# A change to a kernel

A Trainium2 kernel in Tile. Each change is traced through the code before it is run; then its result is given, and at the end why.

## The inputs

From the reference program:

~~~python
D_MODEL = 1024
BATCH = 1
SEQ = 512
DEPTH = 2
HEAD_DIM = 64
CONV_CH = 256
CONV_WIDTH = 3
HGRN_HEADS = 4
HGRN_DK = 64
HGRN_DV = 64
HGRN_QK = HGRN_HEADS * HGRN_DK
HGRN_WIDTH = HGRN_HEADS * HGRN_DV
CHUNK = 64
FOX_HEADS = 8
FOX_WIDTH = FOX_HEADS * HEAD_DIM
Q_BLOCK = 128
MIX_WIDTH = CONV_CH + HGRN_WIDTH + FOX_WIDTH
MIX_IN_SIZES = (CONV_CH, CONV_CH, CONV_CH,
                HGRN_QK, HGRN_QK, HGRN_WIDTH, HGRN_WIDTH,
                FOX_WIDTH, FOX_WIDTH, FOX_WIDTH, FOX_HEADS)
MIX_IN = sum(MIX_IN_SIZES)
D_FF = 2816
EPS = 1e-6
MASK_VALUE = -1e30
kernel_name = "hybrid_parallel_conv_hgrn2_fox_macaron"
_drawn_inputs = setup_inputs
def setup_inputs(seed: int = 0) -> dict:
    key = jax.random.key(seed)
    ks = jax.random.split(key, 17)
    nrm = jax.random.normal
    f32 = jnp.float32
    return {
        "x": nrm(ks[0], (BATCH, SEQ, D_MODEL), f32),
        "ffn1_norm": 1.0 + 0.02 * nrm(ks[1], (DEPTH, D_MODEL), f32),
        "ffn1_w_in": nrm(ks[2], (DEPTH, D_MODEL, 2 * D_FF), f32) * D_MODEL ** -0.5,
        "ffn1_w_out": nrm(ks[3], (DEPTH, D_FF, D_MODEL), f32) * D_FF ** -0.5,
        "mix_norm": 1.0 + 0.02 * nrm(ks[4], (DEPTH, D_MODEL), f32),
        "w_mix_in": nrm(ks[5], (DEPTH, D_MODEL, MIX_IN), f32) * D_MODEL ** -0.5,
        "conv_w": nrm(ks[6], (DEPTH, CONV_WIDTH, CONV_CH), f32) * CONV_WIDTH ** -0.5,
        "hgrn_lb_logits": nrm(ks[7], (DEPTH, HGRN_QK), f32),
        "hgrn_out_gain": 1.0 + 0.02 * nrm(ks[8], (DEPTH, HGRN_DV), f32),
        "fox_q_gain": 1.0 + 0.02 * nrm(ks[9], (DEPTH, HEAD_DIM), f32),
        "fox_k_gain": 1.0 + 0.02 * nrm(ks[10], (DEPTH, HEAD_DIM), f32),
        "fox_f_bias": 2.0 + 0.5 * nrm(ks[11], (DEPTH, FOX_HEADS), f32),
        "w_mix_out": nrm(ks[12], (DEPTH, MIX_WIDTH, D_MODEL), f32) * MIX_WIDTH ** -0.5,
        "ffn2_norm": 1.0 + 0.02 * nrm(ks[13], (DEPTH, D_MODEL), f32),
        "ffn2_w_in": nrm(ks[14], (DEPTH, D_MODEL, 2 * D_FF), f32) * D_MODEL ** -0.5,
        "ffn2_w_out": nrm(ks[15], (DEPTH, D_FF, D_MODEL), f32) * D_FF ** -0.5,
    }
def setup_inputs(seed=0):
    import zlib
    import numpy as np
    out = dict(_drawn_inputs(seed))
    spreads = {}
    factors = {'ffn1_norm': 3.086,
     'hgrn_out_gain': 6.995,
     'fox_q_gain': 8.0,
     'fox_k_gain': 8.0,
     'ffn2_norm': 5.439}
    for name, (base, spread) in spreads.items():
        noise = np.random.default_rng([zlib.crc32(name.encode()), seed]).standard_normal(out[name].shape)
        drawn = base * np.exp(spread * noise) if base else spread * noise
        out[name] = __import__('jax').numpy.asarray(drawn.astype(out[name].dtype))
    for name, factor in factors.items():
        out[name] = (out[name] * factor).astype(out[name].dtype)
    return out
~~~

## The kernel

This version passes the check below. Parts that the changes do not touch are left out, as marked.

~~~python
from contextlib import ExitStack
import concourse.bass as bass
import concourse.tile as tile
from concourse import mybir
from concourse._compat import with_exitstack
from concourse.masks import make_identity
F32 = mybir.dt.float32
F32R = mybir.dt.float32r
BF16 = mybir.dt.bfloat16
U8 = mybir.dt.uint8
I32 = mybir.dt.int32
AF = mybir.ActivationFunctionType
# ... lines 13 to 15 left out
SILU = "silu_and_others"
NOSYNC = mybir.DependencyInfo(mybir.DependencyClass.NoSync, mybir.DependencyReason.DATA)
BANKS = {"mm": 3, "sc": 2, "pt": 2, "po": 1}
LOOK, LAG = 3, 1
P = 128
T = 512
D = 1024
DEPTH = 2
KD = D // P
FF = 2816
NFF = FF // P
CHUNKS = ((0, 8), (8, 8), (16, 6))
# ... lines 28 to 33 stand in the diff
CH = 64
NCH = T // CH
HD = 64
NH = 8
C_X, C_B, C_C, H_Q, H_F, H_I, H_G = (256 * i for i in range(7))
F_Q, F_K, F_V, F_F = 1792, 2304, 2816, 3328
NEGATIVE = ("P1", "P7", "P4")
SUM = {
    "P2": (1, 0), "P1": (0, 0), "P5": (0, 0), "P6": (0, 0), "P7": (0, 1), "P3": (1, 1), "P4": (0, 0),
}
def plan(covered):
    into = lambda c: [
        ("I", f, p) for f in range(max(covered, c[0]), c[0] + c[1], 2) for p in ORDER_IN
    ]
    outof = lambda c: [("O", (c, g), p) for p in ORDER_OUT for g in range(2)]
    seq = into(CHUNKS[0])
    for c, pattern in ((0, "IIIIO" + "IIO" * 11 + "IOIO"), (1, "IIIIO" + "IOIIO" * 5 + "IOIOO")):
        ii, oo = iter(into(CHUNKS[c + 1])), iter(outof(c))
        seq += [next(ii if k == "I" else oo) for k in pattern]
        assert next(ii, None) is None and next(oo, None) is None
    at = {s: n for n, s in enumerate(seq)}
    N = len(seq)
    todo, lives, loose = {n: [] for n in range(-1, N)}, [], []
    def when(n, rank, *what):
        todo[max(n, -1)].append((rank, what))
    def between(a, b, *what):
        loose.append((max(a, 0), max(b, 0), what))
# ... lines 61 to 67 left out
    for u in dict.fromkeys((k, w) for k, w, _ in seq):
        kind, w = u
        split = {p: at[kind, w, p] - LEAD for p in ORDER_IN}
        begin = {0: split["P1"] - AHEAD_LOAD, 1: split["P2"] - AHEAD_LOAD, 3: split["P4"] - AHEAD_LOAD}
# ... lines 72 to 103 left out
    for c in range(2):
        n0 = {p: at["O", (c, 0), p] for p in ORDER_OUT}
        last = at["I", CHUNKS[c + 1][0] + (4, 2)[c], "P4"] - 1
# ... lines 107 to 115 left out
    for a, b, what in sorted(loose, key=lambda x: (x[1], x[0])):
# ... lines 117 to 127 left out
class Trunk:
    def __init__(self, ctx, tc):
# ... lines 130 to 132 left out
        self.const = ctx.enter_context(tc.tile_pool(name="const", bufs=1))
        self.res = ctx.enter_context(tc.tile_pool(name="res", bufs=1))
        self.wp = ctx.enter_context(tc.tile_pool(name="wp", bufs=1))
        self.ps = ctx.enter_context(
            tc.tile_pool(name="ps", bufs=1, space=bass.MemoryType.PSUM)
# ... lines 138 to 140 left out
        self.ones_mean = self.const.tile([P, P], F32, tag="ones_mean", name="ones_mean")
        nc.vector.memset(self.ones_mean, 1.0 / D)
        self.epsc = self.const.tile([P, 1], F32, tag="epsc", name="epsc")
        nc.vector.memset(self.epsc, EPS)
        self.xT = self.res.tile([P, KD, T], F32, tag="xT", name="xT")
        self.xh, self.xl = [None] * KD, [None] * KD
        self.uid = 0
        self.ntog = 0
        self.tab, self.tab_users = None, []
        self.chain = {}
    def build_consts(self, scratch):
# ... lines 152 to 172 left out
        pt = scratch(I32)[:, :P]
        nc.gpsimd.iota(ft, pattern=[[1, P]], base=0, channel_multiplier=0)
        nc.gpsimd.iota(pt, pattern=[[0, P]], base=0, channel_multiplier=1)
# ... lines 176 to 180 left out
        nc.vector.tensor_tensor(x, ft, pt, op=ALU.bitwise_xor)
# ... lines 182 to 192 left out
        nc.vector.tensor_scalar(self.maskb, later, scalar1=-1e30, scalar2=None, op0=ALU.mult)
        nc.vector.tensor_tensor(self.utri[:, :P], ftf, ptf, op=ALU.is_ge)
        of = scratch(F32)[:, P:]
        nc.vector.memset(of, 1.0)
        nc.vector.tensor_copy(self.utri[:, P:], of)
    def n(self, s):
        self.uid += 1
        return f"{s}_{self.uid}"
    def bank(self, tag):
        return self.ps.tile([P, T], F32, tag=tag, name=self.n(tag), bufs=BANKS[tag])
    def next4(self):
        self.ntog += 1
        return [self.bank(t) for t in (("mm", "mm", "mm", "po"), ("sc", "sc", "pt", "pt"))[self.ntog % 2]]
    def table(self, name):
        p = self.nc.scalar.preload_act_table_set(name)
        for user in self.tab_users:
            self.tc.add_manual_dep(p.ins, user, NOSYNC, reason="table order")
        self.tab_users = []
        self.tab = p.ins.name
    def act(self, out, in_, func, **kw):
        i = self.nc.scalar.activation(out, in_, func, **kw)
        if self.tab is not None:
            self.tc.add_manual_dep(i.ins, self.tab, NOSYNC, reason="table order")
        self.tab_users.append(i.ins.name)
        return i
    def follow(self, engine, i):
# ... lines 219 to 225 stand in the diff
        s3 = st[:, : kk * c].rearrange("p (k c) -> p k c", k=kk)
        at = 0
        for ap in parts:
# ... lines 229 to 239 stand in the diff
        hh, ll = (hl[:, a + skew : a + skew + n] for a in (0, 1024))
        w = n // pieces
        for c in range(0, n, w):
# ... lines 243 to 249 stand in the diff
    def mm3(self, acc, ah, al, bh, bl, first, last, parted=False, keep=False):
        nc = self.nc
        n = bh.shape[-1]
        for c in (slice(0, n // 2), slice(n // 2, n)) if parted else (slice(0, n),):
            i = nc.tensor.matmul(
                acc[:, c], ah, bh[:, c], start=first and c.start == 0, stop=False,
                skip_group_check=True,
            )
            if keep:
                self.follow("p", i)
        nc.tensor.matmul(acc, ah, bl, start=False, stop=False, skip_group_check=True)
        i = nc.tensor.matmul(acc, al, bh, start=False, stop=last, skip_group_check=True)
        if keep:
            self.follow("p", i)
# ... lines 264 to 270 stand in the diff
            if callable(mid) and k == nk - 2:
# ... lines 272 to 279 stand in the diff
                if end
                else [(job, j) for j in range(kk) for job in jobs]
            )
# ... lines 283 to 295 stand in the diff
            yield
    def xact(self, k):
        return self.xh[k], self.xl[k]
    def begin_norm(self, gain_ap):
        nc = self.nc
        self.gain = self.const.tile([P, KD], F32, tag="gain", name=self.n("gain"), bufs=2)
        nc.sync.dma_start(self.gain, gain_ap.rearrange("(k p) -> p k", p=P))
        self.sqacc = None
    def norm_part(self, j, pool, xj=None, part=None):
        nc = self.nc
        if xj is None:
            xj = self.xT[:, j, :]
        if part != 1:
            x2 = self.res.tile([P, 2, T], F32R, tag=f"x{j}", name=self.n("x2"))
            self.xh[j], self.xl[j] = x2[:, 0, :], x2[:, 1, :]
            a = nc.scalar.activation(self.xh[j], xj, AF.Copy, scale=self.gain[:, j : j + 1])
            b = nc.vector.scalar_tensor_tensor(
                out=self.xl[j], in0=xj, scalar=self.gain[:, j : j + 1], in1=self.xh[j],
                op0=ALU.mult, op1=ALU.subtract,
            )
        if part == 0:
            self.follow("a", a)
            self.follow("v", b)
            return
        if j == 0:
            self.sqacc = self.res.tile([P, T], F32, tag="sqa", name=self.n("sqa"))
            nc.scalar.activation(self.sqacc, xj, AF.Square)
# ... lines 323 to 358 stand in the diff
            last = out is not None
            self.ntog += 1
            if last:
                xs = self.turn_x()
            for dg in range(2):
                banks = self.next4()
                def parts(k, kk, dg=dg):
                    r = slice((f0 + k) * P, (f0 + k + kk) * P)
                    return [w_out[r, dg * 512 : (dg + 1) * 512]]
                spans = [slice(c, c + P) for c in (0, 128, 256, 384)]
                self.stream(
                    [
                        (bk, slice(0, T), c) if last else (bk, c, None)
                        for bk, c in zip(banks, spans)
                    ],
                    parts, lambda k: (self.hh[k // 2][:, k % 2, :], self.hl[k // 2][:, k % 2, :]), nf,
                )
                if last:
                    for i in range(4):
                        o = self.xo[dg * 4 + i]
                        nc.vector.scalar_tensor_tensor(
                            out=o, in0=banks[i], scalar=0.5, in1=xs[dg * 4 + i],
                            op0=ALU.mult, op1=ALU.add,
                        )
                        nc.sync.dma_start(out[0, spans[i], dg * T : (dg + 1) * T], o)
                    continue
                for i in range(4):
                    j = dg * 4 + i
                    xj = self.xT[:, j, :]
                    nc.vector.scalar_tensor_tensor(
                        out=xj, in0=banks[i], scalar=0.5, in1=xj,
                        op0=ALU.mult, op1=ALU.add,
# ... lines 391 to 446 stand in the diff
                [P, 4, T // 2], F32, tag=f"r{('0123', '4512')[c][2 * a + b]}", name=self.n("hq")
            )
        return self.hq[c, a, b]
    def hidden(self, out, g, u, other):
        if other:
            return self.nc.vector.scalar_tensor_tensor(
# ... lines 453 to 495 stand in the diff
            return (
                nc.scalar.activation(hi, src, AF.Copy, scale=-1.0),
                nc.vector.scalar_tensor_tensor(
                    out=lo, in0=src, scalar=-1.0, in1=hi, op0=ALU.mult, op1=ALU.subtract
# ... lines 500 to 506 stand in the diff
        A, V, G, S = (lambda i, e=e: self.follow(e, i) for e in "avgs")
        raw, sums, parts, mov = {}, {}, {}, {}
        def src(u, q):
            kind, w = u
            if kind == "I":
                r, c, v = (q % 2) * 512, (q // 2) * FF + w * P, w_in
            else:
                r, c, v = (CHUNKS[w[0]][0] + 4 * (q % 2)) * P, (q // 2) * 512 + w[1] * 256, w_out
            return v[r : r + 512, c : c + 2 * P].rearrange("(k p) c -> p k c", p=P)
        def load(u, q, tag):
            raw[u, q] = t = self.res.tile([P, 4, 2 * P], F32, tag=f"x{tag}", name=self.n("w"))
            S(nc.sync.dma_start(t, src(u, q)))
        def add(u, q, q2):
            G(nc.gpsimd.dma_start(raw[u, q], src(u, q2), accum_op=ALU.add))
        def total(u, name):
            q = lambda i: raw[u, i]
            if name == "S2" and u[0] == "I":
                sums[u] = fp.tile([P, 4, 2 * P], F32, tag="S", name=self.n("S"), bufs=2)
            t, a, b, op = {
                "S1": lambda: (q(2), q(2), q(3), ALU.add),
                "S2": lambda: (sums.get(u, q(2)), q(2), q(0), ALU.add),
                "S3": lambda: (q(0), sums[u], q(3), ALU.subtract),
                "S4": lambda: (q(1), q(1), sums[u], ALU.add),
            }[name]()
            V(nc.vector.tensor_tensor(t, a, b, op=op))
        def prepare(kind, w, p):
            u = kind, w
            t = {
                "P1": lambda: raw[u, 0], "P2": lambda: raw[u, 1], "P5": lambda: raw[u, 2],
                "P6": lambda: sums[u] if kind == "I" else raw[u, 2], "P7": lambda: raw[u, 0],
                "P3": lambda: raw[u, 1] if kind == "I" else raw[u, 2], "P4": lambda: raw[u, 3],
            }[p]()
            src = t.rearrange("p k c -> p (k c)")
            hl = self.wp.tile([P, 2 * 1024 + 64], F32R, tag="hl", name=self.n("hl"), bufs=3)
            hi, lo = (hl[:, a + SKEW_HELD : a + SKEW_HELD + 1024] for a in (0, 1024))
            A(nc.scalar.copy(hi, src))
            parts[u, p] = [a.rearrange("p (k c) -> p k c", k=4) for a in (hi, lo)]
            return lambda: V(nc.vector.tensor_sub(lo, src, hi))
        def moving(c, p):
            hi, lo = (
                fp.tile([P, 4, H], F32R, tag=f"m{w}", name=self.n("m"), bufs=2) for w in "hl"
# ... lines 548 to 554 left out
        def add_second(u):
            G(nc.gpsimd.dma_start(raw[u, 1], sums[u], accum_op=ALU.add))
        do = {
            "load": load, "add": add, "adds": add_second, "total": total, "moving": moving,
            "hidden": total_hidden,
        }
        def product(u, p, bank, start, stop, parted):
            hi, lo = parts.pop((u, p))
            xh, xl = self.xc[p] if u[0] == "I" else mov[u[1][0], p]
            for i in range(2):
                acc, c = bank[:, i * H : (i + 1) * H], slice(i * P, (i + 1) * P)
                for k in range(4):
                    self.mm3(
                        acc, hi[:, k, c], lo[:, k, c], xh[:, k, :], xl[:, k, :],
                        start and i == 0 and k == 0, stop and i == 1 and k == 3,
                        parted and i == 0 and k == 0, True,
                    )
        tmp = lambda tag: fp.tile([P, T], F32, tag=tag, name=self.n(tag), bufs=2)
        pair = lambda t: t.rearrange("p (i t) -> p i t", i=2)
        tags = {0: (0, 3), 1: (5, 1), 2: (4, 2)}
        self.hh, self.hl = [], []
        names = (("mm", "mm", "mm", "po"), ("sc", "sc", "pt", "pt"))
        def run(n):
            for name, args in steps[n]:
                do[name](*args)
        u = seq[0][:2]
        for q in (2, 0, 3, 1):
            raw[u, q] = t = fp.tile(
                [P, 4, 2 * P], F32, tag=("mh", "ml")[q % 2], name=self.n("w"), bufs=2
            )
# ... lines 585 to 602 stand in the diff
            k = {"P2": "c", "P5": "b", "P3": "b"}.get(p, "a")
            if p in new:
                work[u, k] = bank(kind)
            acc = work[u, k]
            product(u, p, acc, p in new, p in ("P2", "P3", "P4"), n == 0)
            rest = prepare(*seq[n + LEAD]) if n + LEAD < len(seq) else None
            if kind == "O":
                c, g = w
                for r, b, f in {
                    "P2": ((0, 0, -0.5),), "P1": ((0, 0, -0.5),), "P5": ((1, 1, -0.5),),
                    "P6": ((0, 1, -0.5),), "P7": ((1, 1, 0.5),), "P3": ((0, 1, 0.5),),
                    "P4": ((1, 0, 0.5),),
                }[p]:
                    xs = self.xT[:, 4 * r + 2 * g : 4 * r + 2 * g + 2, b * H : (b + 1) * H]
                    V(nc.vector.scalar_tensor_tensor(
                        out=xs, in0=pair(acc), scalar=f, in1=xs, op0=ALU.mult, op1=ALU.add
                    ))
            elif p == "P1":
                work[u, "g1"] = g1 = tmp("g1")
                A(nc.scalar.activation(g1, acc, AF.Copy, scale=-1.0))
            elif p == "P2":
                g1 = work[u, "g1"]
                V(nc.vector.tensor_sub(g1, g1, acc))
                A(self.act(g1, g1, AF.Silu))
            elif p == "P6":
                work[u, "g2"] = g2 = tmp("g2")
                A(nc.scalar.activation(g2, acc, AF.Copy, scale=-1.0))
            elif p == "P5":
                work[u, "u2"] = u2 = tmp("u2")
                A(nc.scalar.activation(u2, acc, AF.Copy, scale=-1.0))
            elif p == "P7":
                u2 = work[u, "u2"]
                V(nc.vector.tensor_add(u2, u2, acc))
            elif p == "P3":
                g2 = work[u, "g2"]
                V(nc.vector.tensor_add(g2, g2, acc))
                A(self.act(g2, g2, AF.Silu))
            else:
                g1, g2, u2 = (work[u, x] for x in ("g1", "g2", "u2"))
                c = next(i for i, (f0, nf) in enumerate(CHUNKS) if f0 <= w < f0 + nf)
                if c < 2:
                    a, k = divmod(w - CHUNKS[c][0], 4)
                    for b, g, v in ((1, g2, u2), (0, g1, acc)):
                        V(self.hidden(
                            self.quarter(fp, c, a, b)[:, k : k + 2, :], pair(g), pair(v), a != b
                        ))
                else:
                    q = (w - CHUNKS[c][0]) // 2
                    y = fp.tile([P, 2, T], F32, tag="S", name=self.n("y"), bufs=2)
                    V(nc.vector.tensor_mul(y[:, :, H:], pair(g2), pair(u2)))
                    V(nc.vector.tensor_mul(y[:, :, :H], pair(g1), pair(acc)))
                    hh, hl = (
                        fp.tile([P, 2, T], F32R, tag=f"r{t}", name=self.n("hh")) for t in tags[q]
                    )
                    self.hh.append(hh)
                    self.hl.append(hl)
            if rest is not None:
                rest()
            if kind == "I" and p == "P4" and w >= CHUNKS[2][0]:
# ... lines 662 to 668 stand in the diff
        def take(*shape):
            nonlocal used
            n = shape[0] * (shape[1] if len(shape) > 1 else 1)
            t = scratch[:, used : used + n]
            used += n
            return t.rearrange("p (l r) -> p l r", r=2) if len(shape) > 1 else t
        lg = take(DEPTH, 2)
        nc.sync.dma_start(lg, logits.rearrange("l (r p) -> p l r", p=P))
        m = take(2)
        nc.vector.tensor_copy(m, lg[:, 0, :])
# ... lines 679 to 683 left out
        self.act(e, e, AF.Exp)
# ... lines 685 to 691 left out
        self.lb = self.const.tile([P, DEPTH, 2], F32, tag="lb", name="lb")
        self.lb1 = self.const.tile([P, DEPTH, 2], F32, tag="lb1", name="lb1")
        cum = take(2)
        nc.vector.tensor_copy(cum, e[:, 0, :])
        for l in range(DEPTH):
# ... lines 697 to 700 left out
            nc.vector.tensor_scalar(
                self.lb[:, l, :], d, scalar1=0.0, scalar2=1.0, op0=ALU.max, op1=ALU.min
            )
            nc.vector.tensor_scalar(
                self.lb1[:, l, :], self.lb[:, l, :], scalar1=-1.0, scalar2=1.0,
                op0=ALU.mult, op1=ALU.add,
            )
        one = take(DEPTH, 2)
        nc.vector.tensor_scalar(
            one, self.lb1, scalar1=0.0, scalar2=-1e30, op0=ALU.is_equal, op1=ALU.mult
        )
        nc.vector.tensor_scalar(
            self.lb1, self.lb1, scalar1=2.0**-40, scalar2=None, op0=ALU.max
# ... lines 714 to 720 stand in the diff
        with tc.tile_pool(name=self.n("mix"), bufs=1) as mp:
            col = lambda name, n: mp.tile([P, n], F32, tag=name, name=self.n(name))
            pair = lambda p, tag, dt=F32: [
                p.tile([P, T], dt, tag=f"{tag}{i}", name=self.n(tag)) for i in range(2)
            ]
            self.yh = pair(mp, "cyh", F32R) + [None, None]
            self.yl = [None] * 4
            self.mp = mp
            og, qkg, fb, cw = col("og", 1), col("qkg", 1), col("fb", NH), col("cw", 6)
            as_col = lambda v: v.rearrange("(p o) -> p o", o=1)
            for h in range(2):
                nc.gpsimd.dma_start(og[64 * h : 64 * h + 64, :], as_col(out_gain))
            nc.gpsimd.dma_start(qkg[:64, :], as_col(q_gain))
            nc.gpsimd.dma_start(qkg[64:, :], as_col(k_gain))
            nc.vector.tensor_scalar(qkg[:64, :], qkg[:64, :], scalar1=HD**-0.5, scalar2=None, op0=ALU.mult)
            nc.gpsimd.dma_start(fb, f_bias.partition_broadcast(P))
            for i in range(3):
                nc.gpsimd.dma_start(
                    cw[:, 2 * i : 2 * i + 2], conv_w[i].rearrange("(c p) -> p c", p=P)
                )
            def cols(*spans):
                return lambda k, kk: [w[k * P : (k + kk) * P, a : a + n] for a, n in spans]
            def features_steps(spans, banks, mid=None):
                bs = [self.bank(t) for t in banks]
                yield from self.stream_steps(
                    [(b, c, None) for b, c in zip(bs, FM2)], cols(*spans), self.xact, KD, mid
                )
                return bs
            def features(*args):
                g = features_steps(*args)
                while True:
                    try:
                        next(g)
                    except StopIteration as e:
                        return e.value
            def tokens(a, banks=("mm", "mm")):
                bs = [self.bank(t) for t in banks]
                jobs = []
                for i in range(4):
                    acc = bs[i // 2][:, 256 * (i % 2) : 256 * (i % 2) + 256]
                    jobs.append((acc, slice(0, 256), TOK[i]) + ((False,) if i % 2 else ()))
                yield from self.stream_steps(jobs, cols((a, 256)), self.xact, KD)
                return bs
# ... lines 764 to 769 stand in the diff
                for i in range(2):
                    nc.vector.tensor_mul(z[i], bz[i], inv)
                for i in range(2):
                    nc.vector.tensor_mul(sg[i], bg[i], inv)
                self.table(SILU)
                for i in range(2):
                    self.act(sg[i], sg[i], AF.Silu)
                self.table(LNEXP)
                ib = self.bank("pt")
                for i in range(4):
                    nc.tensor.matmul(
                        ib[:, i : i + 1], inv[0:1, TOK[i]], self.ones_r[0:1, 0:1],
# ... lines 782 to 785 left out
                nc.vector.scalar_tensor_tensor(
                    out=self.inv2, in0=self.invc, scalar=1.0 / HD, in1=self.invc,
                    op0=ALU.mult, op1=ALU.mult,
# ... lines 789 to 791 left out
                for i in range(2):
                    nc.vector.tensor_mul(q[i], bq[i], inv)
# ... lines 794 to 812 left out
                run = [self.hgrn(l, pr, hp, z[pr], q[pr], q2[pr], v, sg[pr], og) for pr in range(2)]
# ... lines 814 to 829 left out
            with tc.tile_pool(name=self.n("at"), bufs=1) as ap_:
# ... lines 831 to 851 left out
                order = [2, 3, 4, 5, 0, 1, 6, 7]
                def rows(k0, a, n):
# ... lines 854 to 856 left out
                def act(k0):
                    return lambda k: (self.yh[order[k0 + k]], self.yl[order[k0 + k]])
                def add(j, bank):
                    nc.vector.tensor_add(self.xT[:, j, :], bank, self.xT[:, j, :])
                def most():
                    for dg in range(4):
                        banks = [self.bank("mm") for _ in range(2)]
# ... lines 864 to 872 left out
                for dg in range(2):
                    banks = self.next4()
# ... lines 875 to 890 left out
        nc.scalar.activation(y, u, AF.Copy, scale=tap(2))
# ... lines 892 to 908 left out
    def hgrn(self, l, pr, hp, z, q, q2, v, sg, og):
# ... lines 910 to 912 left out
        lb, lb1 = self.lb[:, l, pr : pr + 1], self.lb1[:, l, pr : pr + 1]
# ... lines 914 to 927 left out
        self.act(k, t, AF.Exp, bias=lb1)
# ... lines 929 to 974 left out
        A = own("A", [P, 2, 4, P])
        A8 = A.rearrange("p h i t -> p (h i) t")
        for lev in range(7):
# ... lines 978 to 980 left out
            if lev < 2:
# ... lines 982 to 997 left out
                else:
                    m = self.lmask[:, 0, 1::2].unsqueeze(1).to_broadcast([P, 8, P // 2])
                    nc.vector.copy_predicated(A8[:, :, 1::2], m, d.to_broadcast([P, 8, P // 2]))
                    S2 = own("lk", [P, NCH - 1, P])
# ... lines 1002 to 1050 left out
        o, sq, r, t = tmp(), tmp(), tmp(), tmp()
# ... lines 1052 to 1055 left out
        nc.tensor.matmul(mb, self.ones_blk, sq, start=True, stop=True)
        self.act(r, mb, AF.Ln, bias=self.epsc)
        self.act(r, r, AF.Exp, scale=-0.5)
# ... lines 1059 to 1071 left out
        self.act(a, a, AF.Ln, bias=1.0)
# ... lines 1073 to 1090 left out
    def fox_qkv(self, mp, hf, tokens, half):
        nc = self.nc
        qk = mp.tile([P, 4, 4, 2, HD], F32, tag="qk", name=self.n("qk"), bufs=2)
        for w, a in enumerate((F_Q, F_K)):
            for bi, bank in enumerate((yield from tokens(a + 256 * hf, ("mm", "po" if w and not hf else "mm")))):
                src = bank.rearrange("p (i h d) -> p i h d", i=2, h=4)
# ... lines 1097 to 1108 left out
        V = mp.tile([P, 4, 4, 2, HD], F32R, tag="V", name=self.n("V"), bufs=2)
        for bi, bank in enumerate((yield from tokens(F_V + 256 * hf))):
            for i in (2 * bi, 2 * bi + 1):
                src = bank[:, 256 * (i % 2) : 256 * (i % 2) + 256].rearrange("p (h d) -> p h d", d=HD)
# ... lines 1113 to 1143 left out
    def fox_attend(self, pool, hf, qkv, g):
        nc = self.nc
        qk, V = qkv
# ... lines 1147 to 1165 left out
        def values(h, i, PH, PL):
# ... lines 1167 to 1196 left out
        for n, (h, i) in enumerate(items):
# ... lines 1198 to 1203 left out
            if i % 2 == 0:
                PH, PL = (
# ... lines 1206 to 1223 left out
        res, self.xo = [], []
# ... lines 1225 to 1237 left out
    def open_x(self, x, gain, fp, k, loaded=False):
        if not loaded:
            if k == 0:
                self.xb = {j: self.load_x(x, j, fp) for j in (0, 1)}
                self.begin_norm(gain)
            for j in (k, k + 1):
                self.norm_part(j, fp, self.xb[j], 0)
            return
        for j in (k + 2, k + 3):
            if j < KD:
                self.xb[j] = self.load_x(x, j, fp)
        for j in (k, k + 1):
            self.open_rest(j, fp)
    def open_rest(self, j, fp):
        self.nc.vector.tensor_copy(self.xT[:, j, :], self.xb[j])
        self.norm_part(j, fp, self.xb.pop(j), 1)
    def load_x(self, x, j, fp):
        nc = self.nc
        xs = fp.tile([P, T], F32, tag=f"x{'hl'[j % 2]}{j // 2}", name=self.n("xs"))
        xs = xs.rearrange("p (i d) -> p i d", i=4)
        nc.sync.dma_start(xs, x[0, :, j * P : (j + 1) * P].rearrange("(i p) d -> p i d", p=P))
        b = self.bank(("sc", "mm")[self.ntog % 2] if j % 4 < 3 else ("pt", "po")[self.ntog % 2])
        for i in range(4):
            nc.tensor.transpose(b[:, i * P : (i + 1) * P], xs[:, i, :], self.ident)
        return b
@with_exitstack
def trunk_kernel(
    ctx, tc, x, ffn1_norm, ffn1_w_in, ffn1_w_out, mix_norm, w_mix_in, conv_w,
    hgrn_lb_logits, hgrn_out_gain, fox_q_gain, fox_k_gain, fox_f_bias, w_mix_out,
    ffn2_norm, ffn2_w_in, ffn2_w_out, out,
):
    k = Trunk(ctx, tc)
    k.table(LNEXP)
# ... lines 1271 to 1281 stand in the diff
            out=out if l + 1 == DEPTH else None,
        )
_INS = [
    "x", "ffn1_norm", "ffn1_w_in", "ffn1_w_out", "mix_norm", "w_mix_in", "conv_w",
    "hgrn_lb_logits", "hgrn_out_gain", "fox_q_gain", "fox_k_gain", "fox_f_bias",
    "w_mix_out", "ffn2_norm", "ffn2_w_in", "ffn2_w_out",
]
def kernel(**inputs):
    import numpy as np
# ... lines 1291 to 1294 left out
    for name in _INS:
        a = np.ascontiguousarray(inputs[name])
        arrays[f"in_{name}_dram"] = a
        args.append(
# ... lines 1299 to 1307 left out
~~~

## The check

Each version is built for the chip and then run in the instruction-level simulator with its race detector on. The run must end, and the outputs must be finite and agree with the reference within bounds. A version can fail by a data race, a semaphore race, a deadlock, NaN or inf, wrong values, a read of memory that it has not written, or a refusal by the build. The simulator fills memory that was never written with NaN and refuses most reads of bytes that still belong to an earlier tile. Tile gives a tile its slot at its first write; tiles of one tag take their slots in the order in which the code first writes them, while other ready work may be reordered; a deadlock over slots is found when the kernel is built. The race detector takes semaphore waits and drains, with what follows from them, as order. Queue order serves between TensorE's matmuls and transposes, except in the row-tile case below; on another engine it does not order a compute instruction's write after an earlier compute instruction's read, whatever the distance. It also counts as data races, when nothing orders them, two engines on one PSUM bank and 32-partition quadrant, reads included; two matmuls from different row tiles of one tiling mode into one bank and quadrant; and two Pool instructions in which different Q7 cores both read or both write the same 16 partitions, the cores being counted from each operand's start partition. A wait on an engine's compute instruction covers its earlier compute instructions. Most reads of SBUF or PSUM bytes last written under another tensor's name are refused, padding included.

## Change 1, to the kernel above

~~~diff
--- before.py
+++ after.py
@@ -28,6 +28,19 @@
 ORDER_IN = ("P1", "P2", "P6", "P5", "P7", "P3", "P4")
 ORDER_OUT = ("P2", "P1", "P5", "P6", "P7", "P3", "P4")
 LEAD = 3
+ENTRY = {
+    4: {
+        3: "sum of squares", 5: "norm, x 0 0", 6: "P1, x 1 0", 7: "x 0 1, + 0 0 0 1, P2", 8: "P5, x 1 1",
+        9: "clear 0, + 0 0 1 1", 10: "P6, sum, clear 1, values 0", 11: "values 1, + 0 1 1 1, P7",
+        12: "P3", 13: "clear 2, values 2, + 0 0 1 0, P4", 15: "clear 3, values 3",
+    },
+    6: {
+        5: "sum of squares", 7: "norm, x 0 0", 8: "x 1 0, clear 0, clear 1", 9: "x 0 1, P1, + 0 0 0 1",
+        10: "P2, values 0, values 1, x 1 1", 11: "P5, clear 2, + 0 0 1 1", 12: "P6, values 2, sum, clear 3",
+        13: "values 3, + 0 1 1 1, P7", 14: "P3", 15: "+ 0 0 1 0, P4", 17: "clear 4, values 4",
+        19: "clear 5, values 5",
+    },
+}
 AHEAD_LOAD, AHEAD_SUM = 4, 4
 SKEW_HELD, SKEW_MOVING = 16, 48
 EPS = 1e-6
@@ -219,7 +232,7 @@
         if engine in self.chain:
             self.tc.add_manual_dep(i.ins, self.chain[engine], NOSYNC, reason="given order")
         self.chain[engine] = i.ins.name
-    def granule(self, parts, kk, ahead=True, skew=0):
+    def granule(self, parts, kk, ahead=True, skew=0, keep=False):
         nc = self.nc
         c = sum(ap.shape[1] for ap in parts)
         st = self.wp.tile([P, 1024], F32, tag="st", name=self.n("st"), bufs=2)
@@ -229,11 +242,11 @@
             w = ap.shape[1]
             nc.sync.dma_start(s3[:, :, at : at + w], ap.rearrange("(k p) c -> p k c", p=P))
             at += w
-        with self.tc.high_priority() if ahead else ExitStack():
-            hi, lo = self.parted(st[:, : kk * c], 1 if ahead else kk, skew)
+        with self.tc.high_priority() if ahead and not keep else ExitStack():
+            hi, lo = self.parted(st[:, : kk * c], 1 if ahead else kk, skew, keep)
         h3, l3 = (a.rearrange("p (k c) -> p k c", k=kk) for a in (hi, lo))
         return [(h3[:, i, :], l3[:, i, :]) for i in range(kk)]
-    def parted(self, src, pieces=1, skew=0):
+    def parted(self, src, pieces=1, skew=0, keep=False):
         nc = self.nc
         n = src.shape[1]
         hl = self.wp.tile([P, 2 * 1024 + 64], F32R, tag="hl", name=self.n("hl"), bufs=3)
@@ -243,7 +256,7 @@
             hi, lo = hh[:, c : c + w], ll[:, c : c + w]
             a = nc.scalar.copy(hi, src[:, c : c + w])
             b = nc.vector.tensor_sub(lo, src[:, c : c + w], hi)
-            if pieces > 1:
+            if pieces > 1 or keep:
                 self.follow("a", a)
                 self.follow("v", b)
         return hh, ll
@@ -264,7 +277,7 @@
     def stream(self, *args, **kw):
         for _ in self.stream_steps(*args, **kw):
             pass
-    def stream_steps(self, jobs, parts_of, act, nk, mid=None, pre=None):
+    def stream_steps(self, jobs, parts_of, act, nk, mid=None, pre=None, deal=None):
         k = 0
         while k < nk:
             kk = min(2, nk - k)
@@ -272,8 +285,10 @@
                 mid()
             if pre is not None:
                 pre(k)
+            if deal is not None:
+                deal(k)
             skew = SKEW_MOVING if jobs[0][2] is not None and jobs[0][0].shape[-1] < T else 0
-            rows = self.granule(parts_of(k, kk), kk, pre is None, skew)
+            rows = self.granule(parts_of(k, kk), kk, pre is None, skew, deal is not None)
             end = k + kk == nk
             order = (
                 [(job, j) for job in jobs for j in range(kk)]
@@ -283,13 +298,11 @@
             for n, ((acc, cols, toks, *more), j) in enumerate(order):
                 if pre is not None and n == len(order) // 2:
                     pre(k, True)
-                if isinstance(mid, tuple) and (k, len(order) // 2) == (mid[0], n):
-                    mid[1]()
                 ah, al = act(k + j)
                 hi, lo = rows[j]
                 first, last = k + j == 0 and not more, end and j == kk - 1
                 if toks is None:
-                    self.mm3(acc, hi[:, cols], lo[:, cols], ah, al, first, last)
+                    self.mm3(acc, hi[:, cols], lo[:, cols], ah, al, first, last, False, deal is not None)
                 else:
                     self.mm3(acc, ah[:, toks], al[:, toks], hi[:, cols], lo[:, cols], first, last)
             k += kk
@@ -323,36 +336,38 @@
         else:
             sq = pool.tile([P, T], F32, tag=self.tt, name=self.n("sq"), bufs=self.tb)
             nc.scalar.activation(sq, xj, AF.Square)
-            nc.vector.tensor_add(self.sqacc, self.sqacc, sq)
+            nc.gpsimd.tensor_add(self.sqacc, self.sqacc, sq)
     def rsqrt(self, out, v, r, t):
         nc = self.nc
-        self.act(t, r, AF.Square)
-        nc.vector.scalar_tensor_tensor(out=t, in0=v, scalar=EPS, in1=t, op0=ALU.add, op1=ALU.mult)
-        nc.vector.tensor_scalar(t, t, scalar1=-0.5, scalar2=1.5, op0=ALU.mult, op1=ALU.add)
-        nc.vector.tensor_mul(out, r, t)
+        return [
+            ("a", self.act(t, r, AF.Square)),
+            ("v", nc.vector.scalar_tensor_tensor(
+                out=t, in0=v, scalar=EPS, in1=t, op0=ALU.add, op1=ALU.mult
+            )),
+            ("v", nc.vector.tensor_scalar(t, t, scalar1=-0.5, scalar2=1.5, op0=ALU.mult, op1=ALU.add)),
+            ("v", nc.vector.tensor_mul(out, r, t)),
+        ]
     def end_norm(self, bank, pool):
-        nc = self.nc
-        nc.tensor.matmul(bank, self.ones_mean, self.sqacc, start=True, stop=True)
+        self.sum_norm(bank)
+        self.take_norm(bank, pool)
+    def sum_norm(self, bank):
+        return self.nc.tensor.matmul(bank, self.ones_mean, self.sqacc, start=True, stop=True)
+    def take_norm(self, bank, pool):
         r = pool.tile([P, T], F32, tag=self.tt, name=self.n("nr"), bufs=self.tb)
         t = pool.tile([P, T], F32, tag=self.tt, name=self.n("nt"), bufs=self.tb)
         self.table(LNEXP)
-        self.act(r, bank, AF.Ln, bias=self.epsc)
-        self.act(r, r, AF.Exp, scale=-0.5)
+        i = [("a", self.act(r, bank, AF.Ln, bias=self.epsc)), ("a", self.act(r, r, AF.Exp, scale=-0.5))]
         self.inv = self.res.tile([P, T], F32, tag="inv", name=self.n("inv"))
-        self.rsqrt(self.inv, bank, r, t)
+        return i + self.rsqrt(self.inv, bank, r, t)
     def ffn(self, w_in, w_out, next_gain, covered, begin=None, out=None):
         nc = self.nc
         tc = self.tc
         with tc.tile_pool(name=self.n("ffn"), bufs=1) as fp:
             self.tt, self.tb = "g2", 2
             if begin is not None:
-                x, gain, logits = begin
+                x, gain = begin
             self.hq = {}
-            halved = self.halved(fp, w_in, w_out, covered)
-            finish = self.cover(fp, w_in, covered, begin, halved)
-            for n, _ in enumerate(halved):
-                if n in (1, 3):
-                    finish(n // 2)
+            self.cover(fp, w_in, w_out, covered, begin)
             f0, nf = CHUNKS[-1]
             if next_gain is not None:
                 self.begin_norm(next_gain)
@@ -391,56 +406,74 @@
                     )
                     if next_gain is not None:
                         self.norm_part(j, fp)
-    def cover(self, fp, w_in, covered, begin, then):
+    def cover(self, fp, w_in, w_out, covered, begin):
         nc = self.nc
         if begin is not None:
-            x, gain, logits = begin
+            x, gain = begin
+        A, V = (lambda i, e=e: self.follow(e, i) for e in "av")
+        norm, tiles, values = [], [], {}
+        halved = self.halved(fp, w_in, w_out, covered, lambda n: deal(n))
+        def clear(t):
+            gi = fp.tile([P, T], F32, tag="g2", name=self.n("gi"), bufs=2)
+            ui = fp.tile([P, T], F32, tag="u2", name=self.n("ui"), bufs=2)
+            pg, pu = tiles[t]
+            V(nc.vector.tensor_mul(gi, pg, self.inv))
+            V(nc.vector.tensor_mul(ui, pu, self.inv))
+            A(self.act(gi, gi, AF.Silu))
+            values[t] = gi, ui
+        def value(t):
+            a, k = divmod(t, 4)
+            gi, ui = values.pop(t)
+            for b in range(2):
+                V(self.hidden(
+                    self.quarter(fp, 0, a, b)[:, k, :],
+                    *(v[:, 256 * b : 256 * b + 256] for v in (gi, ui)), a != b,
+                ))
+        def deal(n):
+            for what in filter(None, ENTRY[covered].get(n, "").split(", ")):
+                name, *at = what.split()
+                at = [int(v) if v.isdigit() else v for v in at]
+                if what == "sum of squares":
+                    norm.append(self.bank("pt" if self.ntog % 2 == 0 else "po"))
+                    self.follow("p", self.sum_norm(norm[0]))
+                elif name == "norm":
+                    for e, i in self.take_norm(norm[0], fp):
+                        self.follow(e, i)
+                    self.table(SILU)
+                    self.signs()
+                elif name == "x":
+                    self.normalise(fp, *at)
+                elif name == "+":
+                    x, y = (self.xn[tuple(v)] for v in (at[:2], at[2:]))
+                    V(nc.vector.tensor_add(x, x, y))
+                elif name == "clear":
+                    clear(*at)
+                elif name == "values":
+                    value(*at)
+                elif name == "sum":
+                    self.first_sum()
+                else:
+                    self.operand(fp, name)
         for f in range(0, covered, 2):
             banks = self.next4()
             def parts(k, kk, f=f):
                 r = slice(k * P, (k + kk) * P)
                 return [w_in[r, f * P : (f + 2) * P], w_in[r, FF + f * P : FF + (f + 2) * P]]
-            opening = f == 0
-            def norm():
-                self.end_norm(self.bank("pt" if self.ntog % 2 == 0 else "po"), fp)
-                self.xparts = self.halves_of_x(fp)
-                for _ in range(2 if begin is not None else 7):
-                    next(self.xparts)
+            opening = f == 0 and begin is not None
             self.stream(
                 [(bk, slice(c, c + P), None) for bk, c in zip(banks, (0, 256, 128, 384))],
-                parts, self.xact, KD,
-                (2, norm) if opening and begin is None else None,
-                (lambda *a: self.open_x(x, gain, fp, *a)) if opening and begin else None,
-            )
-            if opening and begin is not None:
+                parts, self.xact, KD, None,
+                (lambda *a: self.open_x(x, gain, fp, *a)) if opening else None,
+                None if opening else (lambda k, f=f: deal(2 * f + k // 2)),
+            )
+            tiles += [banks[:2], banks[2:]]
+            if opening:
                 nt = iter(["xh4", "xl4", "xh5", "xl5", "xh6", "xl6", "r2", "r3", "r4", "r5"])
                 self.build_consts(lambda dt: fp.tile([P, T], dt, tag=next(nt), name=self.n("c")))
-                self.lower_bounds(logits, fp.tile([P, T], F32, tag="g1", name=self.n("lb"), bufs=2))
-                norm()
-            if f == 2:
-                for _ in self.xparts:
-                    pass
-            if f + 4 == covered or f + 2 == covered:
-                next(then)
-            if opening:
-                self.table(SILU)
-            def finish(i, f=f, banks=banks):
-                self.finish(fp, f, i, banks[2 * i], banks[2 * i + 1], f + 2 == covered)
-            if f + 2 < covered:
-                for i in range(2):
-                    finish(i)
-        return finish
-    def finish(self, fp, f, i, pg, pu, keep):
-        nc = self.nc
-        gi = fp.tile([P, T], F32, tag="g2", name=self.n("gi"), bufs=2)
-        ui = fp.tile([P, T], F32, tag="u2", name=self.n("ui"), bufs=2)
-        A, V = ((lambda i, e=e: self.follow(e, i)) if keep else (lambda i: i) for e in "av")
-        V(nc.vector.tensor_mul(gi, pg, self.inv))
-        V(nc.vector.tensor_mul(ui, pu, self.inv))
-        A(self.act(gi, gi, AF.Silu))
-        a, k = divmod(f + i, 4)
-        for b in range(2):
-            V(self.hidden(self.quarter(fp, 0, a, b)[:, k, :], *(t[:, 256 * b : 256 * b + 256] for t in (gi, ui)), a != b))
+            if f + 4 == covered:
+                next(halved)
+        for _ in halved:
+            pass
     def quarter(self, fp, c, a, b):
         if (c, a, b) not in self.hq:
             self.hq[c, a, b] = fp.tile(
@@ -453,43 +486,31 @@
                 out=out, in0=g, scalar=-1.0, in1=u, op0=ALU.mult, op1=ALU.mult
             )
         return self.nc.vector.tensor_mul(out, g, u)
-    def halves_of_x(self, fp):
-        nc = self.nc
+    def signs(self):
+        self.ngain = self.const.tile([P, KD], F32, tag="ngain", name=self.n("ngain"))
+        self.nc.vector.tensor_scalar(
+            self.ngain, self.gain, scalar1=-1.0, scalar2=None, op0=ALU.mult
+        )
+        self.xn, self.xc = {}, {}
+    def normalise(self, fp, a, b):
         H = T // 2
-        self.ngain = self.const.tile([P, KD], F32, tag="ngain", name=self.n("ngain"))
-        nc.scalar.activation(self.ngain, self.gain, AF.Copy, scale=-1.0)
-        X = {}
-        for a, b in ((0, 0), (1, 0), (1, 1), (0, 1)):
-            X[a, b] = t = fp.tile([P, 4, H], F32, tag=f"r{2 + 2 * a + b}", name=self.n("xn"))
-            for k in range(4):
-                i = 4 * a + k
-                nc.vector.scalar_tensor_tensor(
-                    out=t[:, k, :], in0=self.xT[:, i, b * H : (b + 1) * H],
-                    scalar=(self.gain if a == b else self.ngain)[:, i : i + 1],
-                    in1=self.inv[:, b * H : (b + 1) * H], op0=ALU.mult, op1=ALU.mult,
-                )
-        q = lambda a, b: X[a, b]
-        add = lambda x, y: nc.vector.tensor_add(q(*x), q(*x), q(*y))
-        self.xc = {}
-        def part(name):
-            c = ORDER_IN.index(name)
-            src = q(*SUM[name])
-            hi, lo = (
-                fp.tile([P, 4, H], F32R, tag=f"x{w}{c}", name=self.n("xc")) for w in "hl"
-            )
-            self.two(hi, lo, src, name in NEGATIVE)
-            self.xc[name] = hi, lo
-        yield part("P1")
-        add((0, 0), (0, 1))
-        yield part("P2")
-        yield part("P3")
-        yield part("P5")
-        add((0, 0), (1, 1))
-        add((0, 1), (1, 1))
-        yield part("P6")
-        add((0, 0), (1, 0))
-        yield part("P7")
-        yield part("P4")
+        t = fp.tile([P, 4, H], F32, tag=f"r{2 + 2 * a + b}", name=self.n("xn"))
+        for k in range(4):
+            i = 4 * a + k
+            self.follow("v", self.nc.vector.scalar_tensor_tensor(
+                out=t[:, k, :], in0=self.xT[:, i, b * H : (b + 1) * H],
+                scalar=(self.gain if a == b else self.ngain)[:, i : i + 1],
+                in1=self.inv[:, b * H : (b + 1) * H], op0=ALU.mult, op1=ALU.mult,
+            ))
+        self.xn[a, b] = t
+    def operand(self, fp, name):
+        c = ORDER_IN.index(name)
+        hi, lo = (
+            fp.tile([P, 4, T // 2], F32R, tag=f"x{w}{c}", name=self.n("xc")) for w in "hl"
+        )
+        a, v = self.two(hi, lo, self.xn[SUM[name]], name in NEGATIVE)
+        self.follow("a", a), self.follow("v", v)
+        self.xc[name] = hi, lo
     def two(self, hi, lo, src, other):
         nc = self.nc
         if other:
@@ -500,7 +521,7 @@
                 ),
             )
         return nc.scalar.copy(hi, src), nc.vector.tensor_sub(lo, src, hi)
-    def halved(self, fp, w_in, w_out, covered):
+    def halved(self, fp, w_in, w_out, covered, deal):
         nc = self.nc
         H = T // 2
         seq, steps = plan(covered)
@@ -585,18 +606,18 @@
             S(nc.sync.dma_start(t, src(u, q)))
         add(u, 2, 3)
         yield
-        total(u, "S2")
-        for s in seq[: LEAD - 1]:
-            prepare(*s)()
-        run(-1)
+        self.first_sum = lambda: total(u, "S2")
         yield
-        prepare(*seq[LEAD - 1])()
         ring = {"I": (self.ntog + 1) % 2, "O": self.ntog % 2}
         used = {"I": 0, "O": 0}
         work = {}
         def bank(kind):
             used[kind] += 1
             return self.bank(names[ring[kind]][(used[kind] - 1) % 4])
+        for n, s in enumerate(seq[:LEAD]):
+            deal(2 * covered + n)
+            prepare(*s)()
+        run(-1)
         for n, (kind, w, p) in enumerate(seq):
             u = kind, w
             new = ("P1", "P2", "P5")
@@ -662,7 +683,7 @@
                 A(nc.scalar.copy(hh, y))
                 V(nc.vector.tensor_sub(hl, y, hh))
             run(n)
-            yield
+            deal(2 * covered + LEAD + n)
     def lower_bounds(self, logits, scratch):
         nc = self.nc
         used = 0
@@ -714,7 +735,7 @@
         )
         self.act(self.lb1, self.lb1, AF.Ln)
         nc.vector.tensor_add(self.lb1, self.lb1, one)
-    def mix(self, l, w, w_out, conv_w, out_gain, q_gain, k_gain, f_bias, next_gain):
+    def mix(self, l, w, w_out, conv_w, out_gain, q_gain, k_gain, f_bias, next_gain, logits):
         nc, tc = self.nc, self.tc
         FM2 = [slice(0, P), slice(P, 2 * P)]
         TOK = [slice(c, c + P) for c in (0, 128, 256, 384)]
@@ -764,6 +785,8 @@
             with tc.tile_pool(name=self.n("hg"), bufs=1) as hp:
                 self.tt, self.tb = "t", 8
                 bz = features([(H_F, 256)], ("mm", "mm"), lambda: self.end_norm(self.bank("pt"), hp))
+                if l == 0:
+                    self.lower_bounds(logits, hp.tile([P, T], F32, tag="t", name=self.n("lb"), bufs=8))
                 bg = features([(H_G, 256)], ("mm", "po"))
                 inv = self.inv
                 z, q, sg = pair(hp, "z"), pair(hp, "q"), pair(hp, "sg")
@@ -1271,11 +1294,11 @@
     for l in range(DEPTH):
         k.ffn(
             ffn1_w_in[l], ffn1_w_out[l], mix_norm[l], 4 if l else 6,
-            begin=(x, ffn1_norm[0], hgrn_lb_logits) if l == 0 else None,
+            begin=(x, ffn1_norm[0]) if l == 0 else None,
         )
         k.mix(
             l, w_mix_in[l], w_mix_out[l], conv_w[l], hgrn_out_gain[l], fox_q_gain[l],
-            fox_k_gain[l], fox_f_bias[l], ffn2_norm[l],
+            fox_k_gain[l], fox_f_bias[l], ffn2_norm[l], hgrn_lb_logits,
         )
         k.ffn(
             ffn2_w_in[l], ffn2_w_out[l], ffn1_norm[l + 1] if l + 1 < DEPTH else None, 4,
~~~

### Trace

1. The diff, hunk by hunk.
- `ENTRY`: a table of named actions per `covered`, indexed by step.
- `granule`, `parted`, `stream_steps`: new `keep` and `deal`. Copies, subtractions and some matmuls join chains "a", "v" and "p". The tuple form of `mid` goes.
- `norm_part`: the `sqacc` addition moves from Vector to GpSimd.
- `rsqrt` now returns a list; `end_norm`: split into `sum_norm` (one matmul into a bank) and `take_norm` (tag `self.tt`, and `inv`).
- `cover`: `clear` (tags g2 and u2, PSUM tiles), `value` (r tags), `deal`. `finish` is removed.
- `halves_of_x` becomes `signs`, `normalise` (r2 to r5) and `operand` (xh/xl tags).
- `halved`: `first_sum`, three prepares, `deal` calls.
- `mix`: `lower_bounds` moves here with an `hp` tile of tag t. The call sites follow.

2. Step numbers. For `f`, `deal(2 * f + k // 2)` with k = 0, 2, 4, 6 gives 0–3, 4–7 and 8–11. `halved` goes on with `deal(2 * covered + n)`, then `deal(2 * covered + LEAD + n)`. With covered 4 these are 8–10 and 11 onward; with covered 6 they are 12–14 and 15 onward. For l = 0 the first ffn has covered 6 and `begin`, so `opening` is true at f = 0 and no deal runs there; the table for 6 begins at 5.

3. Is each operand made before use? Product n runs after deal 10 + n (covered 4) or 14 + n (covered 6). P1, P2, P6, P5, P7, P3, P4 are dealt at 6, 7, 10, 8, 11, 12, 13, against limits 10 to 16. For 6 they fall at 9, 10, 12, 11, 13, 14, 15, against 14 to 20. All are in time.

4. Are the sums the same? Before, P5 took 00+01, P6 took 00+01+11, P7 took 01+11, and P4 took all four. In the table for 4, `+ 0 0 0 1` precedes P5, `+ 0 0 1 1` precedes P6, `+ 0 1 1 1` precedes P7 and `+ 0 0 1 0` precedes P4; P1 is made at 6, before any addition. For 6, P1 stands before `+ 0 0 0 1` within step 9. The values agree.

5. `first_sum` is set on the second resumption of `halved`, before deals 10 and 12. Its late-bound `u` is still `seq[0][:2]`, because the main loop has not started. The third prepare, P6, reads `sums[u]`, which deal 10 or 12 creates. This closes.

6. GpSimd `tensor_add` on `sqacc` and `sq`: both are F32 SBUF tiles, and the Trainium skill's PSUM page bars GpSimd only from PSUM. The operands are legal.

7. `lower_bounds` in `mix` uses `self.act` with Exp and Ln. The `mid` of the preceding `features` runs `end_norm`, whose `take_norm` calls `self.table(LNEXP)`, so the set is right. Outside `lower_bounds`, `self.lb` is read first in `hgrn`, later. The scratch tile is [P, T] F32, as are the other tag t tiles in `take_norm`.

8. Slots of g2 and u2, two each, covered 4. gi0 and gi1 follow r and t. Unit 0's g2 at n = 2 takes gi0's slot, free after `values 0`. gi2 and gi3 pass through the other slot, each freed by its `values`. u2 runs ui0, ui1, ui2, the work tile of n = 3, then ui3. No cycle is found.

9. PSUM with covered 4. At deal 3 (f = 0), `bank("pt" if self.ntog % 2 == 0 else "po")` takes one bank from the set that f = 0 does not hold. The f = 2 tile needing that slot is first written after it and waits for `take_norm` at deal 5. Ln follows on "a" only behind granule 4's copy, which needs the slot of granule 1 in `hl`; no f = 2 matmul stands before it on "a" or "v". This drains.

10. PSUM with covered 6, first ffn. `self.ntog = 0` at construction. At f = 0 `next4` makes ntog 1 and returns index 1: sc, sc, pt, pt. `BANKS` gives pt two slots, so f = 0 holds both. `tiles += [banks[:2], banks[2:]]` keeps them, and tile 1 is the pt pair.
At f = 2 ntog becomes 2, giving mm, mm, mm, po. Granule 4 writes all four before deal 5. All 3 + 2 + 2 + 1 = 8 banks are then owned.

11. Deal 5: "sum of squares" runs with ntog 2, which is even, so `self.bank("pt")` is requested. Can a pt slot free first? The pt tiles of f = 0 are last read in `clear(1)`, listed at step 8: `V(nc.vector.tensor_mul(gi, pg, self.inv))` and the same for `pu`. Each tile's release depends on all its accessors. `clear(1)` reads `self.inv`, which `rsqrt` writes in `take_norm` at step 7 from `norm[0]`. That is the very bank whose matmul has no slot.

12. The cycle: the sum matmul waits for a pt slot; the slot waits for `clear(1)`; that waits for `inv`; `inv` waits for Ln and the multiply of `take_norm`, which read the sum matmul's output. Could reordering break it? The norm's pt tile comes third in its tag, after both f = 0 tiles, and those two are first written in the opening stream. `load_x` takes mm and po at ntog 1, so it does not alter pt. Delaying f = 2 would free only mm and po, not pt.

13. Did the removed code avoid this? It called `norm()` right after the opening stream, with ntog 1, and so took po before f = 2 wrote it. The later `finish` calls then cleared f = 0. That order is gone for covered 6. Some of `build_consts` is left out; no printed line outside `next4` changes ntog before this point.

14. Remaining places, briefly. `values 4` at step 17 reuses r2 and r3, whose last readers are P4 at 15 and P7 at 13. f = 4 at covered 6 reuses sc and pt after `clear 0, clear 1` at 8, which would be in order if `inv` existed.

15. Weighing: the only fault found is the slot cycle of steps 10 to 12. It lies in the first ffn, holds on every schedule, and is met when slots are assigned at build. The forecast is a deadlock reported by the build.

Verdict before the run: it deadlocks (chance of passing: 3 in 100).

### Result

The version deadlocked.

~~~text
DeadlockException: Deadlock detected!
Tile w_120_749 (needed by I-750, InstDMACopy from kernel.py::539) is waiting for a slot of tag 'x0' of pool 'res' (bufs=1); all of that tag's slots are held by x2_11_101.
Tile gain_658_5334 (needed by I-5335, InstDMACopy from kernel.py::315) is waiting for a slot of tag 'gain' of pool 'const' (bufs=2); all of that tag's slots are held by gain_10_99, gain_361_3422.
Tile st_93_601 (needed by I-602, InstDMACopy from kernel.py::243) is waiting for a slot of tag 'st' of pool 'wp' (bufs=2); all of that tag's slots are held by st_73_503, st_88_561.
Tile pt_63_423 (needed by I-424, InstMatmult from kernel.py::354) is waiting for a slot of tag 'pt' of pool 'ps' (bufs=2); all of that tag's slots are held by pt_4_83, pt_5_84.
If the tiles on a line above must be live at the same time, raise bufs= for their tag or give some of them another tag.
  line 1327, in kernel: with tile.TileContext(nc) as tc:
~~~

## Trying a fix

Steps 10 to 12 found this: `pt_63_423`, needed by the sum matmul at line 354, waits while `pt_4_83` and `pt_5_84` hold both slots. A repair must request the bank at `ntog` 1, before f = 2 writes `po`. The table for 4 already asks at step 3.

~~~diff
--- before.py
+++ after.py
@@ -36,5 +36,5 @@
     },
     6: {
-        5: "sum of squares", 7: "norm, x 0 0", 8: "x 1 0, clear 0, clear 1", 9: "x 0 1, P1, + 0 0 0 1",
+        3: "sum of squares", 7: "norm, x 0 0", 8: "x 1 0, clear 0, clear 1", 9: "x 0 1, P1, + 0 0 0 1",
         10: "P2, values 0, values 1, x 1 1", 11: "P5, clear 2, + 0 0 1 1", 12: "P6, values 2, sum, clear 3",
         13: "values 3, + 0 1 1 1, P7", 14: "P3", 15: "+ 0 0 1 0, P4", 17: "clear 4, values 4",
@@ -469,4 +469,5 @@
             tiles += [banks[:2], banks[2:]]
             if opening:
+                deal(3)
                 nt = iter(["xh4", "xl4", "xh5", "xl5", "xh6", "xl6", "r2", "r3", "r4", "r5"])
                 self.build_consts(lambda dt: fp.tile([P, T], dt, tag=next(nt), name=self.n("c")))
~~~

After the opening stream `ntog` is 1, so the sum takes `po` before f = 2 writes it. The fourth bank of f = 2 then waits for `take_norm` at step 7. Only granules 4, 5 and 6 stand before that on "a" and "v", and they fit the three `hl` slots exactly, so the wait ends. `clear 0, clear 1` then free `sc` and `pt` for f = 4. The remaining risk is a later fault that this deadlock hid. Chance of passing: 83 in 100.

The patched version passed the check.

The run confirms the cause and that no second fault was hidden; it was in the simulator, not on a chip. The patch cures the fault: the slot cycle is gone, and the step table stays but for the sum of `covered` 6, which moves from step 5 to step 3. The `po` matmuls of f = 2, and those behind them on "p", wait for `take_norm`; before the change, too, the norm's bank took `po` ahead of f = 2. The forecast's "Only granules 4, 5 and 6" is false: opening copies join "a" and "v" too, through `if pieces > 1 or keep`. They need nothing that f = 2 or the norm makes, so the wait still ends. The forecast's "must request the bank at `ntog` 1" is too strong: since slots are given at the first write, asking for `po` by name at step 4, ahead of the first matmul of f = 2, would give the same order.

## Why change 1 failed

Deciding rule: a tile holds its slot until all its accessors are done, and a cycle of such waits stops the build. It follows from Tile's release, which depends on all accessors, and from slots being given at the first write. Before the change, the first ffn ran `norm()` after the opening stream and before the `next4` of f = 2, while `ntog` was still 1, so the parity chose a tag that f = 0 did not hold.

On a chip. The build stops while the instructions are being ordered, so no program exists and nothing reaches a chip.

The trace in hindsight. Steps 10 to 12 decided it, and they hold: the parity at `ntog` 2, the two slots of pt held by f = 0, and the loop through `clear(1)` and `inv`.

Step 13 rested partly on left-out lines of `build_consts`, and said so; the message and the pass of the patched version agree with it. Steps 8 and 9 found no cycle for `covered` 4. The failing run stopped at the build and could not show that alone; the patched version leaves that table as it was and passes, which bears them out. The trace named no second fault, and none appeared.

To carry over. When a change moves the first write of a tile, work out its tag anew (here a toggle sets it) and list which tiles hold that tag's slots at that point. If none is free, at least one holder must have accessors that can all finish without the result of the request, directly or through other waits.
